# A change to a kernel

A Trainium2 kernel in Tile. Each change is traced through the code before it is run; then its result is given, and at the end why.

## The inputs

From the reference program:

~~~python
D_MODEL = 1024
BATCH = 1
SEQ = 512
DEPTH = 2
MEM_LEN = 256
GRID_W = 64
CHUNK = 128
Q_BLOCK = 128
EPS = 1e-6
GM_GROUPS = 4
GM_GROUP_DIM = 128
GM_WIDTH = GM_GROUPS * GM_GROUP_DIM
HEAD_DIM = 64
N_Q_HEADS = 8
N_KV_HEADS = 2
Q_PER_KV = N_Q_HEADS // N_KV_HEADS
ATT_WIDTH = N_Q_HEADS * HEAD_DIM
KV_WIDTH = N_KV_HEADS * HEAD_DIM
ROPE_THETA = 10000.0
MIX_WIDTH = GM_WIDTH + ATT_WIDTH
IN_WIDTH = 2 * GM_WIDTH + ATT_WIDTH + 2 * KV_WIDTH
SPLITS = (GM_WIDTH, 2 * GM_WIDTH, 2 * GM_WIDTH + ATT_WIDTH, 2 * GM_WIDTH + ATT_WIDTH + KV_WIDTH)
X_HEADS = 4
X_HEAD_DIM = D_MODEL // X_HEADS
N_EXPERTS = 16
EC_FACTOR = 2
EXPERT_FF = 1024
kernel_name = 'hybrid_gmlp_gqa_ec_encoder'
_drawn_inputs = setup_inputs
def setup_inputs(seed: int = 0) -> dict:
    key = jax.random.key(seed)
    ks = jax.random.split(key, 24)
    def nrm(k, shape, scale):
        return jax.random.normal(k, shape, jnp.float32) * scale
    def gain(k, shape):
        return 1.0 + 0.05 * jax.random.normal(k, shape, jnp.float32)
    L, D = DEPTH, D_MODEL
    return {
        'x': nrm(ks[0], (BATCH, SEQ, D), 1.0),
        'mem': nrm(ks[1], (BATCH, MEM_LEN, D), 1.0),
        'mix_norm_g': gain(ks[2], (L, D)),
        'w_in': nrm(ks[3], (L, D, IN_WIDTH), D ** -0.5),
        'gm_v_norm_g': gain(ks[4], (L, GM_WIDTH)),
        'gm_w_s': nrm(ks[5], (L, GM_GROUPS, CHUNK, CHUNK), CHUNK ** -0.5),
        'gm_b_s': gain(ks[6], (L, GM_GROUPS, CHUNK)),
        'q_norm_g': gain(ks[7], (L, HEAD_DIM)),
        'k_norm_g': gain(ks[8], (L, HEAD_DIM)),
        'branch_norm_g': gain(ks[9], (L, 2, GM_WIDTH)),
        'w_out': nrm(ks[10], (L, MIX_WIDTH, D), MIX_WIDTH ** -0.5),
        'xattn_norm_g': gain(ks[11], (L, D)),
        'mem_norm_g': gain(ks[12], (D,)),
        'xattn_w_q': nrm(ks[13], (L, D, D), D ** -0.5),
        'xattn_w_kv': nrm(ks[14], (L, D, 2 * D), D ** -0.5),
        'xattn_w_o': nrm(ks[15], (L, D, D), D ** -0.5),
        'ffn_norm_g': gain(ks[16], (L, D)),
        'w_router': nrm(ks[17], (L, D, N_EXPERTS), D ** -0.5),
        'w_gate': nrm(ks[18], (L, N_EXPERTS, D, EXPERT_FF), D ** -0.5),
        'w_up': nrm(ks[19], (L, N_EXPERTS, D, EXPERT_FF), D ** -0.5),
        'w_down': nrm(ks[20], (L, N_EXPERTS, EXPERT_FF, D), EXPERT_FF ** -0.5),
        'final_norm_g': gain(ks[21], (D,)),
    }
def setup_inputs(seed=0):
    import zlib
    import numpy as np
    out = dict(_drawn_inputs(seed))
    spreads = {}
    factors = {'xattn_norm_g': 5.971, 'mem_norm_g': 5.861, 'ffn_norm_g': 2.703}
    for name, (base, spread) in spreads.items():
        noise = np.random.default_rng([zlib.crc32(name.encode()), seed]).standard_normal(out[name].shape)
        drawn = base * np.exp(spread * noise) if base else spread * noise
        out[name] = jnp.asarray(drawn.astype(out[name].dtype))
    for name, factor in factors.items():
        out[name] = (out[name] * factor).astype(out[name].dtype)
    return out
~~~

## The kernel

This version passes the check below. Parts that the changes do not touch are left out, as marked.

~~~python
import functools
import itertools
import math
from contextlib import ExitStack
import numpy as np
import concourse.bass as bass
import concourse.mybir as mybir
F32 = mybir.dt.float32
F32R = mybir.dt.float32r
I32 = mybir.dt.int32
BF16 = mybir.dt.bfloat16
AF = mybir.ActivationFunctionType
ALU = mybir.AluOpType
AX = mybir.AxisListType
PSUM = bass.MemoryType.PSUM
P = 128
D = 1024
S = 512
L = 2
M = 256
TT = S // P
KD = D // P
NE = 16
CAP = 64
FF = 1024
NH = 8
EPS = 1e-6
class Pieces:
    def __init__(self, t):
        self.t, self.i = t, 0
    def tile(self, shape, dt, name, tag):
        i, n = self.i, shape[1]
        self.i = (i + n) % self.t.shape[1]
        return self.t[:, i:i + n]
def build(tc, a, out):
# ... lines 36 to 38 left out
    def pool(stack, name, bufs=1, **kw):
        return stack.enter_context(tc.tile_pool(name=name, bufs=bufs, reuse_waits="tile", **kw))
    base = pool(es, "base")
    wk = pool(es, "wk", 2)
    RD, RM = 4, 15
    kvp = pool(es, "kvp", 2, side="right")
    KV_FROM = 3
    ring, spare, loads = [None], [False], [0]
    ps = ent(tc.tile_pool(name="ps", bufs=4, space=PSUM))
    def bank(tag):
        return ps.tile([P, 512], F32, name=tag, tag=tag, bufs=4 if tag == "acc" else 2)
    turn = [0]
    def bank2():
        turn[0] ^= 1
        return bank("ms"[turn[0]])
    def slot(shape, dt, nm):
        loads[0] += 1
        if spare[0] and loads[0] % 8 == 0:
            return kvp.tile(shape, dt, name=nm, tag="k")
        return ring[0].tile(shape, dt, name=nm, tag="w")
    def load(src, b, c):
        t = slot([P, b, c], F32, "w")
        nc.sync.dma_start(t, src)
        return t
    def split_ps(p, hi, lo, col=None):
        if col is None:
            first = nc.scalar.activation(hi, p, AF.Copy)
            nc.vector.tensor_tensor(lo, p, hi.bitcast(F32), op=ALU.subtract)
        else:
            first = nc.scalar.activation(hi, p, AF.Copy, scale=col)
            nc.vector.scalar_tensor_tensor(lo, p, col, hi.bitcast(F32), op0=ALU.mult, op1=ALU.subtract)
        return first
    def mm3(o, lh, ll, rh, rl, start, stop):
        nc.tensor.matmul(o, lh, rh, start=start, stop=False)
        nc.tensor.matmul(o, lh, rl, start=False, stop=False)
        nc.tensor.matmul(o, ll, rh, start=False, stop=stop)
    def sumsq(dst, src, n):
        j = wk.tile([P, 512], BF16, name="junk", bufs=1)
        return nc.scalar.activation(j[:, 0:n], src, AF.Square, accum_out=dst)
    def rstd_from(dst, ssq, n, more=None):
        sh = list(ssq.shape)
        w = max(math.prod(sh[1:]), TT)
        if len(sh) == 2:
            v, t = (wk.tile([P, w], F32, name=nm, tag=f"{nm}{w}")[:, 0:sh[1]] for nm in ("nv", "nt"))
        else:
            v, t = (wk.tile(sh, F32, name=nm, tag=f"{nm}{w}") for nm in ("nv", "nt"))
        vec = nc.vector
        if more is None:
            vec.tensor_scalar(v, ssq, n * EPS, None, op0=ALU.add)
        else:
            vec.scalar_tensor_tensor(v, ssq, n * EPS, more, op0=ALU.add, op1=ALU.add)
        y = dst.bitcast(I32)
        vec.tensor_scalar(y, v.bitcast(I32), 1, None, op0=ALU.arith_shift_right)
        vec.tensor_scalar(y, y, -1, 0x5F3759DF, op0=ALU.mult, op1=ALU.add)
        vec.tensor_tensor(t, dst, dst, op=ALU.mult)
        vec.tensor_tensor(t, t, v, op=ALU.mult)
        vec.scalar_tensor_tensor(t, t, -10 / 3, t, op0=ALU.add, op1=ALU.mult)
        vec.scalar_tensor_tensor(dst, t, 5.0, dst, op0=ALU.add, op1=ALU.mult)
        c = 3 / 8 * n ** 0.5
        vec.scalar_tensor_tensor(t, dst, -9 / 128 * c, dst, op0=ALU.mult, op1=ALU.mult)
        vec.tensor_tensor(t, t, v, op=ALU.mult)
        return vec.scalar_tensor_tensor(dst, t, 1.5 * c, dst, op0=ALU.add, op1=ALU.mult)
    pe = [None]
    def warm(n, after):
        p = bank("acc")
        for _ in range(n):
            nosync(nc.tensor.matmul(p[:, 0:P], ident, ident, start=True, stop=True), after, "fills a wait")
    def x_stats():
        return (wk.tile([P, 2, TT], F32, name="ssq_x", tag="ssq_x"), wk.tile([P, TT], F32, name="r_x", tag="r_x"))
    def half_sumsq(ssq, t, half, src=None):
        return sumsq(ssq[:, half, t:t + 1], (x if src is None else src)[:, t, half * 512:(half + 1) * 512], 512)
    def tsl(t):
        return slice(t * P, (t + 1) * P)
    def nosync(after, before, why):
        tc.add_manual_dep(after.ins, before.ins.name,
                          mybir.DependencyInfo(mybir.DependencyClass.NoSync, mybir.DependencyReason.DATA), reason=why)
    WARM = (12, (2, 1, 1, 1, 1, 1, 1, 1), 4, 3)
    x = base.tile([P, TT, D], F32, name="x")
    xin = a["x"].rearrange("(t p) d -> p t d", p=P)
    nc.sync.dma_start(x[:, 0], xin[:, 0])
    ident = base.tile([P, P], F32, name="ident")
    nc.scalar.dma_start(ident, a["cst"][:, 0:P])
    cols = base.tile([P, 80], F32, name="cols")
    nc.scalar.dma_start(cols, a["cols"])
    rkc = base.tile([P, P + 1], F32, name="rkc")
    earlier, slots = rkc[:, 0:P], rkc[:, P:]
    wrt = base.tile([P, KD, L * NE], F32, name="wrt")
    sel = base.tile([P, L, NE], F32, name="sel")
    ones = base.tile([P, 1], F32, name="ones")
    nc.vector.memset(ones, 1.0)
    ones_b = base.tile([P, 64], BF16, name="ones_b")
    nc.vector.memset(ones_b, 1.0)
    C_MIX, C_XAT, C_FFN, C_BR, C_MEM, C_BS = 0, 16, 32, 48, 64, 72
    def col(base_, l, k):
        return cols[:, base_ + l * 8 + k:base_ + l * 8 + k + 1]
    def x_transposed(hs, t, halves=(0, 1), tag=None):
        for half in halves:
            p = bank(tag) if tag else bank2()
            for kk in range(4):
                k = half * 4 + kk
                nc.tensor.transpose(p[:, tsl(kk)], x[:, t, tsl(k)], ident)
            p3 = p.rearrange("p (k s) -> p k s", k=4)
            last = split_ps(p3, hs[half][0][:, :, tsl(t)], hs[half][1][:, :, tsl(t)])
        return last
    def aT_tiles(aTp):
        return [(aTp.tile([P, 4, S], F32R, name="ah", tag="aT"), aTp.tile([P, 4, S], F32R, name="al", tag="aT"))
                for _ in range(2)]
    def stream(wp, src, c0, width, gain=None):
        kp = 2048 // width
        n = 512 // width
        v = src.rearrange("(k p) c -> p k c", p=P)
        nk = v.shape[1]
        for k0 in range(0, nk, kp):
            wt = load(v[:, k0:k0 + kp, c0:c0 + width], kp, width)
            yield from split_w(wp, wt, k0, gain)
    def split_sb(src, hi, lo, eng):
        nc.scalar.activation(hi, src, AF.Copy)
        eng.tensor_tensor(lo, src, hi.bitcast(F32), op=ALU.subtract)
    def split_w(wp, wt, k0, gain=None, eng=None):
        kp, width = wt.shape[1], wt.shape[2]
        n = 512 // width
        for s0 in range(0, kp, n):
            hi = wp.tile([P, n, width], F32R, name="wh", tag="wh")
            lo = wp.tile([P, n, width], F32R, name="wl", tag="wl")
# ... lines 163 to 168 left out
            yield [(k0 + s0 + i, hi[:, i], lo[:, i]) for i in range(n)]
    def tok_group(wp, tag, aT, src, c0, width, evac, gain=None, post=None, mids=(), by=None, parts=None):
        mids = list(mids)
        banks = [bank(tag) if tag else bank2() for _ in range(TT)]
        nk = src.shape[0] // P
        def mm(part, t):
            for k, wh, wl in part:
                h, lo = aT[k // 4]
                mm3(banks[t][:, 0:width], h[:, k % 4, tsl(t)], lo[:, k % 4, tsl(t)], wh, wl, k == 0, k == nk - 1)
        held = []
# ... lines 179 to 197 left out
        for t in range(TT):
            evac(t, banks[t][:, 0:width])
    mem_src = a["mem"].rearrange("(t p) d -> p t d", p=P)
    def kv_tiles():
        spare[0] = False
        return kvp.tile([P, KD, M], F32, name="KT", tag="k"), kvp.tile([P, 2, D], F32, name="V", tag="k")
    rm = base.tile([P, 2], F32, name="rm")
    def mem_transposed(mem, mTh, mTl, first):
        if first:
            ssm = wk.tile([P, 2, 2], F32, name="ssm")
            for t in range(2):
                for half in range(2):
                    half_sumsq(ssm, t, half, mem)
            rstd_from(rm, ssm[:, 0], D, ssm[:, 1])
        for t in range(2):
            nc.vector.tensor_scalar(mem[:, t], mem[:, t], rm[:, t:t + 1], None, op0=ALU.mult)
        for k2 in range(KD // 2):
            p = bank2()
            for i in range(2):
                for t in range(2):
                    nc.tensor.transpose(p[:, tsl(i * 2 + t)], mem[:, t, tsl(2 * k2 + i)], ident)
            for i in range(2):
                k = 2 * k2 + i
                split_ps(p[:, i * M:(i + 1) * M], mTh[:, k], mTl[:, k], col(C_MEM, 0, k))
    def kv_stream(wp, l, q):
        return stream(wp, a["xattn_w_kv"][l], q * 512, 512)
    def k_group(wp, n, mTs, KT, parts):
        ac = [bank("acc") for _ in range(4)]
        for part in parts:
            for k, wh, wl in part:
                for c in range(4):
                    mm3(ac[c][:, 0:M], wh[:, tsl(c)], wl[:, tsl(c)], mTs[0][:, k], mTs[1][:, k], k == 0, k == KD - 1)
        for c in range(4):
            nc.scalar.copy(KT[:, n * 4 + c], ac[c][:, 0:M])
    def v_group(wp, n, mTs, V, parts):
        ac = [bank("acc") for _ in range(2)]
        for part in parts:
            for k, wh, wl in part:
                for c in range(2):
                    mm3(ac[c], mTs[0][:, k, tsl(c)], mTs[1][:, k, tsl(c)], wh, wl, k == 0, k == KD - 1)
        for c in range(2):
            nc.scalar.copy(V[:, c, n * 512:(n + 1) * 512], ac[c])
    class Final:
        def __init__(self):
            (a01, self.r), (b01, _) = x_stats(), x_stats()
            self.ssq = [a01[:, 0], a01[:, 1], b01[:, 0], b01[:, 1]]
            o = [slot([P, 2, D], F32, "o") for _ in range(2)]
            self.o = [o[t // 2][:, t % 2] for t in range(TT)]
        def load_gain(self):
            self.fg = slot([P, D], F32, "fg")
            nc.sync.dma_start(self.fg, a["fg"])
        def added(self, c0, cw, t):
            i = (0, 512, 768).index(c0)
            sumsq(self.ssq[i][:, t:t + 1], x[:, t, c0:c0 + cw], cw)
            if i == 2 and t in (0, TT - 1):
                self.scale(0 if t == 0 else 1, t + 1)
# ... lines 254 to 268 left out
    for l in range(L):
# ... lines 270 to 277 left out
        at = pool(s1, f"at{l}")
# ... lines 279 to 293 left out
        rows = at.tile([P, 768], F32, name="rows")
        nc.sync.dma_start(rows, a["rows"][:, l])
        wsT = at.tile([P, 4, P], F32, name="wsT")
        nc.sync.dma_start(wsT, a["wsT"][:, l * 4:(l + 1) * 4])
        rp = at.tile([P, 2, 2, TT, 64], F32, name="rp")
# ... lines 299 to 307 left out
        qd = at.tile([P, TT, 8, 64], F32, name="qd", tag="qd")
        kd = at.tile([P, TT, 2, 64], F32, name="kd")
        vv = at.tile([P, TT, P], F32, name="vv")
        sq = wk.tile([P, TT, 10], F32, name="sq")
        def qk_in(src, dst, nh, i, t, ssq):
            r = rx[:, t:t + 1]
            s3 = src.rearrange("p (h d) -> p h d", h=nh)
            raw = at.tile([P, 8, 64], F32, name="raw", tag="rj", bufs=3)[:, 0:nh]
            nc.scalar.activation(raw, s3, AF.Copy, scale=r)
            j = at.tile([P, 8, 64], F32, name="rj", tag="rj", bufs=3)[:, 0:nh]
# ... lines 318 to 321 left out
            t1 = at.tile([P, 8, 64], F32, name="rt", tag="rj", bufs=3)[:, 0:nh]
# ... lines 323 to 329 left out
        def kv_evac(t, b):
            qk_in(b[:, 0:P], kd[:, t], 2, 1, t, sq[:, t, 8:10])
            nc.scalar.activation(vv[:, t], b[:, P:M], AF.Copy, scale=rx[:, t:t + 1])
        banks = [bank2() for _ in range(TT)]
        parts = [[], []]
        def kv_mm(half, t):
            if t == 0:
                for part in split_w(wp, kv_w[half], half * 4, gmix):
                    parts[half] += part
            for k, wh, wl in parts[half]:
                h, lo = hT[half]
                mm3(banks[t][:, 0:256], h[:, k % 4, tsl(t)], lo[:, k % 4, tsl(t)], wh, wl, k == 0, k == KD - 1)
# ... lines 342 to 347 left out
        for half, t in seq:
            nosync(half_sumsq(ssq, t, half), last, "after the transposed tokens")
        rstd_from(rx, ssq[:, 0], D, ssq[:, 1])
        for t in range(TT):
            kv_evac(t, banks[t][:, 0:256])
        def pair_transposed(src, h):
            p = bank("m")
            for t in range(TT):
                nc.tensor.transpose(p[:, tsl(t)], src[:, t, h:h + 2].rearrange("p h d -> p (h d)"), ident)
            return p
        HALF = (slice(0, 64), slice(64, P))
        ks = []
        def k_scaled():
            rk = wk.tile([P, TT, 2], F32, name="rk")
            rstd_from(rk, sq[:, :, 8:10], 64)
            nc.vector.tensor_tensor(kd, kd, rk[:, :, :, None].broadcast_to([P, TT, 2, 64]), op=ALU.mult)
        kp = []
        def k_stack(i):
            if i == 0:
                kp.append(pair_transposed(kd, 0))
            p, own, other = kp[0], HALF[i], HALF[1 - i]
            kh = at.tile([P, S], F32R, name="kh", bufs=2)
            kl = at.tile([P, S], F32R, name="kl", bufs=2)
            split_ps(p[own], kh[own], kl[own])
            nc.scalar.activation(kh[other], p[own], AF.Copy)
            nc.vector.tensor_tensor(kl[other], p[own], kh[own].bitcast(F32), op=ALU.subtract)
            ks.append((kh, kl))
        def rest():
            pass
# ... lines 377 to 379 left out
        qsc = wk.tile([P, TT, 8], F32, name="qsc")
        rstd_from(qsc, sq[:, :, 0:8], 64)
        nqsc = wk.tile([P, TT, 8], F32, name="nqsc")
        nc.vector.tensor_scalar(nqsc, qsc, -0.125, None, op0=ALU.mult)
        nc.vector.tensor_scalar(qsc, qsc, 0.125, None, op0=ALU.mult)
        ath = atp.tile([P, 4, S], F32R, name="ath", tag="a2")
        atl = atp.tile([P, 4, S], F32R, name="atl", tag="a2")
        sqs = at.tile([P, S], F32, name="sqs")
        last_exp = [None]
        def q_stack(h):
            p = pair_transposed(qd, h)
            both = []
            for i in range(2):
                own, other = HALF[i], HALF[1 - i]
                qs = at.tile([P, S], F32R, name="qs", bufs=3)
                nc.scalar.activation(qs[own], p[own], AF.Copy)
                nc.vector.tensor_tensor(qs[other], p[own], qs[own].bitcast(F32), op=ALU.subtract)
                both.append(qs)
            return both
        def probs(h, qs, t):
# ... lines 400 to 403 left out
            m = wk.tile([P, 1], F32, name="m", bufs=4)
            nc.vector.tensor_reduce(m, s, axis=AX.X, op=ALU.max)
            nb = wk.tile([P, 1], F32, name="nb", bufs=4)
            nc.vector.tensor_tensor(nb, m, nqsc[:, t, h:h + 1], op=ALU.mult)
            pt = at.tile([P, S], F32, name="P", bufs=7)
            rs = wk.tile([P, 1], F32, name="rs", bufs=4)
            last_exp[0] = nc.scalar.activation(pt, s, AF.Exp, bias=nb, scale=qsc[:, t, h:h + 1], accum_out=rs)
            ri = wk.tile([P, 1], F32, name="ri", bufs=4)
# ... lines 412 to 414 left out
        def p_transposed(Ps, kt):
            p = bank("m")
            for t in range(TT):
                nc.tensor.transpose(p[:, tsl(t)], Ps[t][:, tsl(kt)], ident)
            o = at.tile([P, S], F32, name="PT", bufs=5)
            nc.scalar.copy(o, p)
            return o
        def pv_step(pv, hp, kt, pair):
            kvh = hp // 2
            for i in range(2):
                nc.tensor.matmul(pv[i * 64:(i + 1) * 64], vv[:, kt, kvh * 64:(kvh + 1) * 64], pair[i],
                                 start=kt == 0, stop=kt == TT - 1)
        def pv_out(pv, hp):
            if hp == 0:
                nc.scalar.activation(sqs, pv, AF.Square)
            else:
                sqt = at.tile([P, S], F32, name="sqt", tag="rj", bufs=3)
                nc.scalar.activation(sqt, pv, AF.Square)
                nc.gpsimd.tensor_tensor(sqs, sqs, sqt, op=ALU.add)
            split_ps(pv, ath[:, hp], atl[:, hp], col(C_BR, l, 4 + hp))
# ... lines 435 to 453 left out
        v = at.tile([P, TT, S], F32, name="v")
        u = at.tile([P, TT, S], F32, name="u", tag="qd")
        ssv = wk.tile([P, TT], F32, name="ssv")
        tok_group(wp, "acc", hT, w_in, 512, 512,
                  lambda t, b: nc.vector.tensor_scalar(v[:, t], b, rx[:, t:t + 1], None, op0=ALU.mult), gmix)
        def gelu(dst, src, **kw):
            g = nc.scalar.activation(dst, src, AF.Gelu_apprx_tanh, **kw)
            nosync(g, last_exp, "one table switch")
# ... lines 462 to 465 left out
        rv = wk.tile([P, TT], F32, name="rv")
# ... lines 467 to 470 left out
        r_at = wk.tile([P, TT], F32, name="r_at")
# ... lines 472 to 475 left out
        def out_proj(tag, pair, r0, n, r, **kw):
            def evac(t, b):
                xs_ = x[:, t, n * 512:(n + 1) * 512]
                nc.vector.scalar_tensor_tensor(xs_, b, r[:, t:t + 1], xs_, op0=ALU.mult, op1=ALU.add)
            tok_group(wp, tag, [pair], a["w_out"][l][r0:r0 + 512], n * 512, 512, evac, **kw)
        ssg = wk.tile([P, TT], F32, name="ssg")
        r_gm = wk.tile([P, TT], F32, name="r_gm")
        gmh = aTp.tile([P, 4, S], F32R, name="gmh", tag="aT")
        gml = aTp.tile([P, 4, S], F32R, name="gml", tag="aT")
# ... lines 485 to 496 left out
        for t in range(TT):
            sumsq(ssg[:, t:t + 1], u[:, t], 512)
        rstd_from(r_gm, ssg, 512)
        s1.close()
        out_proj("acc", (ath, atl), 512, 0, r_at)
        out_proj("acc", (ath, atl), 512, 1, r_at)
        if l == 0:
            mTs = [atp.tile([P, KD, M], F32R, name="mT", tag="a2") for _ in range(2)]
            mem_transposed(load(mem_src, 2, D), *mTs, first=True)
            KT, V = kv_tiles()
        out_proj("acc", (gmh, gml), 0, 0, r_gm)
        s3 = ExitStack()
        xb = pool(s3, f"xb{l}")
        hT = [(aTp.tile([P, 4, S], F32R, name="ah", tag="aT"), aTp.tile([P, 4, S], F32R, name="al", tag="aT")),
              (xb.tile([P, 4, S], F32R, name="ah1", tag="ah1"), xb.tile([P, 4, S], F32R, name="al1", tag="al1"))]
        ssq, rx = x_stats()
        def x1_done(half):
            def f(t):
                x_transposed(hT, t, (half,))
                half_sumsq(ssq, t, half)
            return f
# ... lines 518 to 520 left out
        xsc = wk.tile([P, TT], F32, name="xsc")
        nc.vector.tensor_scalar(xsc, rx, 1.0 / 16.0, None, op0=ALU.mult)
        nxsc = wk.tile([P, TT], F32, name="nxsc")
# ... lines 524 to 527 left out
        qh = xb.tile([P, KD, S], F32R, name="qh")
        ql = xb.tile([P, KD, S], F32R, name="ql")
        def q_group(n):
            ac = [bank("acc") for _ in range(4)]
            for part in stream(wp, a["xattn_w_q"][l], n * 512, 512, (C_XAT, l)):
                for k, wh, wl in part:
                    h, lo = hT[k // 4]
                    for c in range(4):
                        mm3(ac[c], wh[:, tsl(c)], wl[:, tsl(c)], h[:, k % 4], lo[:, k % 4], k == 0, k == KD - 1)
            for c in range(4):
                split_ps(ac[c], qh[:, n * 4 + c], ql[:, n * 4 + c])
        def scores(hp):
            Ps, kk = [], []
            for i in range(2):
                h = 2 * hp + i
                hi = xb.tile([P, 2, M], F32R, name="kh", bufs=2)
                lo = xb.tile([P, 2, M], F32R, name="kl", bufs=2)
                split_ps(KT[:, 2 * h:2 * h + 2], hi, lo)
                kk.append((hi, lo))
            for t in range(TT):
# ... lines 548 to 553 left out
                m = wk.tile([P, 2], F32, name="m2", bufs=4)
                nc.vector.tensor_reduce(m, s.rearrange("p (i m) -> p i m", i=2), axis=AX.X, op=ALU.max)
                nb = wk.tile([P, 2], F32, name="nb2", bufs=4)
                nc.vector.tensor_scalar(nb, m, nxsc[:, t:t + 1], None, op0=ALU.mult)
                pt = xb.tile([P, 2, M], F32, name="P", bufs=8)
                rs = wk.tile([P, 2], F32, name="rs2", bufs=4)
# ... lines 560 to 562 left out
                ri = wk.tile([P, 2], F32, name="ri2", bufs=4)
# ... lines 564 to 576 left out
        for hp, Ps in ((0, P0), (1, P1)):
            oh = aTp.tile([P, 4, S], F32R, name="oh", tag="aT")
            ol = aTp.tile([P, 4, S], F32R, name="ol", tag="aT")
            for i in range(2):
                h = 2 * hp + i
                Vh = xb.tile([P, 2, M], F32R, name="Vh", tag="kh", bufs=2)
                Vl = xb.tile([P, 2, M], F32R, name="Vl", tag="kl", bufs=2)
                split_ps(V[:, :, h * M:(h + 1) * M], Vh, Vl)
                PT = []
                pp = xb.tile([P, 4, S], F32R, name="PT4", tag=("ah1", "al1")[i])
# ... lines 587 to 604 left out
        def o_evac(n):
            def f(t, b):
                w = 256 if n and t == TT - 1 else 512
                for c in range(0, 512, w):
                    xs_ = x[:, t, n * 512 + c:n * 512 + c + w]
                    nc.vector.tensor_tensor(xs_, b[:, c:c + w], xs_, op=ALU.add)
            return f
# ... lines 612 to 615 left out
        lgA = wk.tile([P, TT, NE], F32, name="lgA", bufs=1)
        xt2 = pool(dense, f"x2t{l}", 2)
        x2t = {}
        def x2_transposed(t, half):
            x2t[t, half] = xt2.tile([P, 4, P], F32, name="x2t")
            nq = 2 if half and t == TT - 1 else 1
            w = 4 // nq
            for q in range(nq):
# ... lines 624 to 627 left out
                if nq == 2:
                    dst = wk.tile([P, 1], F32, name="m", bufs=4) if q == 0 else ssq[:, 1, t:t + 1]
                    j = wk.tile([P, 512], BF16, name="junk", bufs=1)[:, 0:w * P]
# ... lines 631 to 639 left out
        def x2_logits(t, half):
            for kk in range(4):
                pe[0] = nc.tensor.matmul(plg[kk * 32:(kk + 1) * 32, tsl(t)], wrt[:, half * 4 + kk], x2t[t, half][:, kk],
                                         start=True, stop=True)
            if half == 1:
                lgp[t] = (xt2.tile([P, P], F32, name="lgp", bufs=1) if t < TT - 1 else
                          xt2.tile([P, 4, P], F32, name="lg3", tag="x2t")[:, 0])
                nc.scalar.copy(lgp[t], plg[:, tsl(t)])
            elif t == TT - 1:
                lgp[0] = xt2.tile([P, 4, P], F32, name="lg0", tag="x2t")
                nc.scalar.copy(lgp[0], plg.rearrange("p (t s) -> p t s", t=TT))
        def x2_summed(t, half):
            pe[0] = nc.tensor.matmul(pl[:, half, t], lgp[t] if half else lgp[0][:, t], sel[:, l], start=True, stop=True)
        def half0_summed():
            for t in range(TT):
                x2_summed(t, 0)
            nc.scalar.copy(lgA, pl[:, 0])
        def x2_done(t):
            x2_transposed(t, 1)
            if t > 1:
                x2_summed(t - 2, 1)
            if t > 0:
                x2_logits(t - 1, 1)
# ... lines 663 to 671 left out
        ext = pool(mo, f"ext{l}", 2)
        mp = pool(mo, f"mo{l}")
        lg = mp.tile([P, TT, NE], F32, name="lg", tag="hs0")
        sm = wk.tile([P, TT], F32, name="sm")
        aff = mp.tile([P, TT, NE // 2, 3], F32, name="aff")
        def bc(v):
            return v[:, :, None].broadcast_to([P, TT, NE])
# ... lines 679 to 690 left out
        def rank_rows(pr):
            ab = [mp.tile([P, S], F32, name="ab", tag=f"hs{e}") for e in range(2)]
            n = 2 if pr == 0 else 1
            for e in range(2):
                for h in range(n):
                    p, w = bank2(), TT // n
                    for t in range(h * w, (h + 1) * w):
                        pe[0] = nc.tensor.transpose(p[:, tsl(t - h * w)],
                                                    aff[:, t, pr, 1 + e:2 + e].broadcast_to([P, P]), ident)
                    (nc.vector.tensor_copy if h and e == 0 else nc.scalar.copy)(
                        ab[e][:, h * w * P:(h + 1) * w * P], p[:, 0:w * P])
            return ab
        last_oS, last_xg = [None], [None]
        def rank_compare(pr, e, ab):
            res = []
            for j in range(TT):
                c = mp.tile([P, S + P], BF16, name="cmp", bufs=4)
# ... lines 708 to 712 left out
                if pr == 0 and e == 0 and j < 3:
                    if j == 0:
                        tie = mp.tile([P, 3, P], BF16, name="tie", tag="xkl", bufs=2)
# ... lines 716 to 725 left out
        def rank_count(pr, e, cs, fill=()):
# ... lines 727 to 735 left out
            if e == 1:
                oSs[pr] = mp.tile([P, S], F32R, name="oS", bufs=2)
                p = cnt.pop(pr)
                for h in range(2 if pr == 0 else 1):
                    hs_ = slice(h * M, S if pr else (h + 1) * M)
                    last_oS[0] = nc.vector.tensor_scalar(oSs[pr][:, hs_], p[:, hs_], slots, None, op0=ALU.is_equal)
        wg_, wu_, wd_ = a["w_gate"][l], a["w_up"][l], a["w_down"][l]
        def wload(src, e, k0, c0, cw=512, kw=4):
            if not xs and c0 > 0 and k0 == 4 and e % 2 and src is not wd_:
                t = ext.tile([P, 4, 512], F32, name="w", tag="x")
                nc.sync.dma_start(t, src[e].rearrange("(k p) c -> p k c", p=P)[:, k0:k0 + 4, c0:c0 + cw])
                return t
            return load(src[e].rearrange("(k p) c -> p k c", p=P)[:, k0:k0 + kw, c0:c0 + cw], kw, cw)
        rsl = mp.tile([P, 8], F32, name="rsl")
        gx = mp.tile([P, 8], F32, name="gx")
        def slot_scalars(pr, oG):
            p = bank2()
            for t in range(TT):
                nc.tensor.matmul(p[:, 0:3], oG[:, t].bitcast(F32), aff[:, t, pr], start=t == 0, stop=t == TT - 1)
            nc.vector.tensor_copy(rsl[:, pr:pr + 1], p[:, 0:1])
            for e in range(2):
                sl = slice(e * 64, (e + 1) * 64)
                nc.vector.tensor_copy(gx[sl, pr:pr + 1], p[sl, 1 + e:2 + e])
        def gather(pr, src):
            split = {}
            def split_tokens(c):
                f = slice(c * M, (c + 1) * M)
                split[c] = []
                early = pr == 0 and c == 1
                for i in range(2):
                    kw = [dict(tag=f"hT{i}"), dict(tag=f"hs{i}")] if early else [dict(bufs=2)] * 2
                    xkh = mp.tile([P, 2, M], F32R, name="xkh", **kw[0])
                    xkl = mp.tile([P, 2, M], F32R, name="xkl", **kw[1])
                    hi = nc.scalar.activation(xkh, src[i][:, :, f], AF.Copy)
                    eng = nc.vector if early else nc.gpsimd
                    lo = eng.tensor_tensor(xkl, src[i][:, :, f], xkh.bitcast(F32), op=ALU.subtract)
                    if early:
                        nosync(lo, last_oS[0], "not waited for yet")
                    elif pr == 0 and c == 2:
                        nosync(hi, last_xg[0], "not waited for yet")
                    split[c].append((xkh, xkl))
            if pr == 0:
                split_tokens(0)
                split_tokens(1)
            oG = mp.tile([P, TT, P], F32R, name="oG")
            n = 2 if pr == 0 else 1
            for h in range(n):
                p, w = bank2(), TT // n
                for t in range(w):
                    pe[0] = nc.tensor.transpose(p[:, tsl(t)], oSs[pr][:, tsl(h * w + t)].bitcast(F32), ident)
                nc.scalar.copy(oG[:, h * w:(h + 1) * w], p[:, 0:w * P].rearrange("p (t s) -> p t s", t=w))
            if pr == 0:
                warm(WARM[3], pe[0])
            xT = mp.tile([P, KD, P], F32, name="xT")
            def gathered(c, between=None):
                if c not in split:
                    split_tokens(c)
                p = bank2()
                for t in range(TT):
                    xkh, xkl = split[c][t // 2]
                    nc.tensor.matmul(p[:, 0:M], oG[:, t], xkh[:, t % 2], start=t == 0, stop=False)
                    nc.tensor.matmul(p[:, 0:M], oG[:, t], xkl[:, t % 2], start=False, stop=t == TT - 1)
                    if between is not None and t == 2:
                        between()
                xg = mp.tile([P, M], F32, name="xg", **(dict(tag="cmp", bufs=4) if pr == 0 and c == 1 else {}))
                last_xg[0] = nc.scalar.copy(xg, p[:, 0:M])
                return xg
            def turned(c, xg):
                p = bank2()
                for i in range(2):
                    nc.tensor.transpose(p[:, tsl(i)], xg[:, tsl(i)], ident)
                g2 = cols[:, C_FFN + l * 8 + 2 * c:C_FFN + l * 8 + 2 * c + 2]
                nc.vector.tensor_tensor(xT[:, 2 * c:2 * c + 2], p[:, 0:M].rearrange("p (i s) -> p i s", i=2),
                                        g2[:, :, None].broadcast_to([P, 2, P]), op=ALU.mult)
            def step(c, more=None):
                xg = gathered(c)
                if more is None:
                    return turned(c, xg)
                turned(more, gathered(more, lambda: turned(c, xg)))
            return oG, xT, step
        warm(WARM[0], pe[0])
        ab = rank_rows(0)
        for e in range(2):
            cs = rank_compare(0, e, ab)
            rank_count(0, e, cs, WARM[1])
        warm(WARM[2], pe[0])
        oG, xT, step = gather(0, (x[:, 0:2], x[:, 2:4]))
        xs = []
        for pr in range(NE // 2):
            ee = (2 * pr, 2 * pr + 1)
            rs1 = rsl[:, pr:pr + 1]
            q = pr + 1
            todo = [[] for _ in range(9)]
            rr, cc, gg = [], {}, []
            def later(i, f, *args):
                todo[i].append(functools.partial(f, *args))
            if q < NE // 2:
                later(0, lambda: rr.extend(rank_rows(q)))
                for e in range(2):
                    later(e, lambda e: cc.update({e: rank_compare(q, e, rr)}), e)
                    later(e + 1, lambda e: rank_count(q, e, cc[e]), e)
                later(3, lambda: gg.extend(gather(q, xs)))
                for c in range(4):
                    later(4 + c, lambda c: gg[2](c), c)
                later(7, lambda: slot_scalars(q, gg[0]))
            def between(i):
                for f in todo[i]:
                    f()
            hTs = [None, None]
            def hidden(n, ga, ua):
                hs = mp.tile([P, 512], F32, name="hs", tag=f"hs{n}")
                nc.scalar.activation(hs, ga, AF.Silu, scale=rs1)
                nc.vector.scalar_tensor_tensor(hs, ua, rs1, hs, op0=ALU.mult, op1=ALU.mult)
                return hs
            def hidden_transposed(n, hs):
                p = bank2()
                for j in range(4):
                    nc.tensor.transpose(p[:, tsl(j)], hs[:, tsl(j)], ident)
                hTs[n] = mp.tile([P, 4, P], F32, name=f"hT{n}")
                nc.vector.tensor_copy(hTs[n], p.rearrange("p (j s) -> p j s", j=4))
            def scatter(c0, cw, y):
                yh = mp.tile([P, 512], F32R, name="yh", tag="xkh", bufs=2)[:, 0:cw]
                yl = mp.tile([P, 512], F32R, name="yl", tag="xkl", bufs=2)[:, 0:cw]
                split_ps(y, yh, yl, gx[:, pr:pr + 1])
                def add():
                    for t in range(TT):
                        o = bank2()[:, 0:cw]
                        nc.tensor.matmul(o, oSs[pr][:, tsl(t)], yh, start=True, stop=False)
                        nc.tensor.matmul(o, oSs[pr][:, tsl(t)], yl, start=False, stop=True)
                        xs_ = x[:, t, c0:c0 + cw]
                        nc.vector.tensor_tensor(xs_, o, xs_, op=ALU.add)
                        if final is not None:
                            final.added(c0, cw, t)
                return add
            hss = []
            for n in range(2):
                acc = [bank("acc") for _ in range(2)]
                for k0 in (0, 4):
                    ws = {(gi, e): wload(src, ee[e], k0, n * 512) for e in range(2) for gi, src in enumerate((wg_, wu_))}
                    if pr == 0 and n == 0:
                        step(0, 1) if k0 == 0 else step(2)
                    for gi in range(2):
                        for k in range(k0, k0 + 4):
                            if pr == 0 and n == 0 and gi == 0 and k == 5:
                                step(3)
                            for e in range(2):
                                nc.tensor.matmul(acc[gi][e * 64:(e + 1) * 64], xT[:, k, e * 64:(e + 1) * 64],
                                                 ws[gi, e][:, k - k0], start=k == 0, stop=k == KD - 1)
                    if n == 1 and k0 == 0:
                        hidden_transposed(0, hss[0])
                    between(2 * n + k0 // 4)
                    if pr == 0 and n == 0 and k0 == 4:
                        slot_scalars(0, oG)
                    if pr == 0 and n == 1 and k0 == 4:
                        for i in range(2):
                            xs.append(ext.tile([P, 2, D], F32, name="xs", tag="x"))
# ... lines 892 to 895 left out
            for n, (c0, cw) in enumerate(parts):
                y = bank("acc")[:, 0:cw]
                for k0, kw in ((0, 4), (4, 4)) if n < 2 else ((0, 4), (4, 2), (6, 2)):
                    wd = [wload(wd_, ee[e], k0, c0, cw, kw) for e in range(2)]
                    for k in range(k0, k0 + kw):
                        for e in range(2):
                            nc.tensor.matmul(y[e * 64:(e + 1) * 64], hTs[k // 4][:, k % 4, e * 64:(e + 1) * 64],
                                             wd[e][:, k - k0], start=k == 0, stop=k == KD - 1)
                    if n == 0 and k0 == 0:
                        hidden_transposed(1, hss[1])
                    if n < 2:
                        between(4 + 2 * n + k0 // 4)
                    if n > 0 and k0 == 0:
                        add()
                if final is not None and n + 1 == len(parts):
                    final.load_gain()
                add = scatter(c0, cw, y)
            add()
            between(8)
            if gg:
                oG, xT, step = gg
            if l + 1 < L and KV_FROM <= pr < KV_FROM + 4:
                n = pr - KV_FROM
                if n == 0:
                    mTs = [slot([P, KD, M], F32R, "mT") for _ in range(2)]
                    kvw = Pieces(slot([P, 4, 512], F32R, "wkv"))
                    KT, V = kv_tiles()
                    mem_transposed(load(mem_src, 2, D), *mTs, first=False)
                (k_group if n < 2 else v_group)(kvw, n % 2, mTs, KT if n < 2 else V, kv_stream(kvw, l + 1, n))
# ... lines 925 to 927 left out
    es.close()
_BIG = ("w_in", "w_out", "xattn_w_q", "xattn_w_kv", "xattn_w_o", "w_gate", "w_up", "w_down")
def host_arrays(inp):
    f = np.float32
    g = {k: np.asarray(v) for k, v in inp.items()}
    arr = {k: np.ascontiguousarray(g[k]) for k in _BIG}
    arr["x"] = np.ascontiguousarray(g["x"].reshape(S, D))
    arr["mem"] = np.ascontiguousarray(g["mem"].reshape(M, D))
    def cols(v):
        return v.reshape(-1, P).T
    arr["cols"] = np.ascontiguousarray(np.concatenate(
        [cols(g["mix_norm_g"]), cols(g["xattn_norm_g"]), cols(g["ffn_norm_g"]), cols(g["branch_norm_g"]),
         cols(g["mem_norm_g"]), cols(g["gm_b_s"])], axis=1))
    qk = []
    for l in range(L):
        for v in (g["q_norm_g"][l], g["k_norm_g"][l]):
            qk += [v, v.reshape(32, 2)[:, ::-1].reshape(64)]
    row = np.stack([np.concatenate([g["gm_v_norm_g"][l]] + qk[4 * l:4 * l + 4]) for l in range(L)])
    arr["rows"] = np.ascontiguousarray(np.broadcast_to(row, (P,) + row.shape))
    arr["fg"] = np.ascontiguousarray(np.broadcast_to(g["final_norm_g"], (P, D)))
    arr["wsT"] = np.ascontiguousarray(g["gm_w_s"].transpose(3, 0, 1, 2).reshape(P, L * 4, P))
    arr["wrt"] = np.ascontiguousarray(g["w_router"].reshape(L, KD, P, NE).transpose(2, 1, 0, 3).reshape(P, KD, L * NE))
    arr["sel"] = np.ascontiguousarray(np.tile(np.eye(32, dtype=f), (4, 1)).reshape(P, L, NE))
    t = np.arange(S)
    fr = np.exp((-math.log(10000.0) * np.arange(16, dtype=f) / f(16)).astype(f)).astype(f)
    ang = np.concatenate([(t // 64).astype(f)[:, None] * fr, (t % 64).astype(f)[:, None] * fr], axis=1)
    c, s = np.cos(ang).astype(f), np.sin(ang).astype(f)
    c2 = np.repeat(c, 2, axis=1)
    s2 = np.stack([-s, s], axis=-1).reshape(S, 64)
    rope = np.stack([c2, s2]).reshape(2, TT, P, 64).transpose(2, 0, 1, 3)
    arr["rope"] = np.ascontiguousarray(rope.astype(f))
    arr["cst"] = np.concatenate([np.eye(P, dtype=f), np.triu(np.ones((P, P), f), 1),
                                 (np.arange(P, dtype=f) % CAP)[:, None]], axis=1)
    return arr
def kernel(**inputs):
# ... lines 963 to 967 left out
    a = {k: nc.dram_tensor("i_" + k, v.shape, mybir.dt.from_np(v.dtype), kind="ExternalInput").ap()
         for k, v in arr.items()}
    out = nc.dram_tensor("o_x", (S, D), F32, kind="ExternalOutput").ap()
# ... lines 971 to 975 left out
~~~

## The check

Each version is built for the chip and then run in the instruction-level simulator with its race detector on. The run must end, and the outputs must be finite and agree with the reference within bounds. A version can fail by a data race, a semaphore race, a deadlock, NaN or inf, wrong values, a read of memory that it has not written, or a refusal by the build. The simulator fills memory that was never written with NaN and refuses most reads of bytes that still belong to an earlier tile. Tile gives a tile its slot at its first write; tiles of one tag take their slots in the order in which the code first writes them, while other ready work may be reordered; a deadlock over slots is found when the kernel is built. The race detector takes semaphore waits and drains, with what follows from them, as order. Queue order serves between TensorE's matmuls and transposes, except in the row-tile case below; on another engine it does not order a compute instruction's write after an earlier compute instruction's read, whatever the distance. It also counts as data races, when nothing orders them, two engines on one PSUM bank and 32-partition quadrant, reads included; two matmuls from different row tiles of one tiling mode into one bank and quadrant; and two Pool instructions in which different Q7 cores both read or both write the same 16 partitions, the cores being counted from each operand's start partition. A wait on an engine's compute instruction covers its earlier compute instructions. Most reads of SBUF or PSUM bytes last written under another tensor's name are refused, padding included.

## Change 1, to the kernel above

~~~diff
--- before.py
+++ after.py
@@ -25,13 +25,6 @@
 FF = 1024
 NH = 8
 EPS = 1e-6
-class Pieces:
-    def __init__(self, t):
-        self.t, self.i = t, 0
-    def tile(self, shape, dt, name, tag):
-        i, n = self.i, shape[1]
-        self.i = (i + n) % self.t.shape[1]
-        return self.t[:, i:i + n]
 def build(tc, a, out):
     nc = tc.nc
     es = ExitStack()
@@ -112,7 +105,7 @@
     def nosync(after, before, why):
         tc.add_manual_dep(after.ins, before.ins.name,
                           mybir.DependencyInfo(mybir.DependencyClass.NoSync, mybir.DependencyReason.DATA), reason=why)
-    WARM = (12, (2, 1, 1, 1, 1, 1, 1, 1), 4, 3)
+    WARM = (10, (2, 1, 1, 1, 1, 1, 1, 1), 2, 1)
     x = base.tile([P, TT, D], F32, name="x")
     xin = a["x"].rearrange("(t p) d -> p t d", p=P)
     nc.sync.dma_start(x[:, 0], xin[:, 0])
@@ -202,23 +195,23 @@
         spare[0] = False
         return kvp.tile([P, KD, M], F32, name="KT", tag="k"), kvp.tile([P, 2, D], F32, name="V", tag="k")
     rm = base.tile([P, 2], F32, name="rm")
-    def mem_transposed(mem, mTh, mTl, first):
-        if first:
-            ssm = wk.tile([P, 2, 2], F32, name="ssm")
+    def mem_stats(mem):
+        ssm = wk.tile([P, 2, 2], F32, name="ssm")
+        for t in range(2):
+            for half in range(2):
+                half_sumsq(ssm, t, half, mem)
+        rstd_from(rm, ssm[:, 0], D, ssm[:, 1])
+    def mem_scaled(mem, eng):
+        for t in range(2):
+            eng.tensor_scalar(mem[:, t], mem[:, t], rm[:, t:t + 1], None, op0=ALU.mult)
+    def mem_turned(mem, mTs, k2):
+        p = bank2()
+        for i in range(2):
             for t in range(2):
-                for half in range(2):
-                    half_sumsq(ssm, t, half, mem)
-            rstd_from(rm, ssm[:, 0], D, ssm[:, 1])
-        for t in range(2):
-            nc.vector.tensor_scalar(mem[:, t], mem[:, t], rm[:, t:t + 1], None, op0=ALU.mult)
-        for k2 in range(KD // 2):
-            p = bank2()
-            for i in range(2):
-                for t in range(2):
-                    nc.tensor.transpose(p[:, tsl(i * 2 + t)], mem[:, t, tsl(2 * k2 + i)], ident)
-            for i in range(2):
-                k = 2 * k2 + i
-                split_ps(p[:, i * M:(i + 1) * M], mTh[:, k], mTl[:, k], col(C_MEM, 0, k))
+                nc.tensor.transpose(p[:, tsl(i * 2 + t)], mem[:, t, tsl(2 * k2 + i)], ident)
+        for i in range(2):
+            k = 2 * k2 + i
+            split_ps(p[:, i * M:(i + 1) * M], mTs[0][:, k], mTs[1][:, k], col(C_MEM, 0, k))
     def kv_stream(wp, l, q):
         return stream(wp, a["xattn_w_kv"][l], q * 512, 512)
     def k_group(wp, n, mTs, KT, parts):
@@ -502,7 +495,11 @@
         out_proj("acc", (ath, atl), 512, 1, r_at)
         if l == 0:
             mTs = [atp.tile([P, KD, M], F32R, name="mT", tag="a2") for _ in range(2)]
-            mem_transposed(load(mem_src, 2, D), *mTs, first=True)
+            mem = load(mem_src, 2, D)
+            mem_stats(mem)
+            mem_scaled(mem, nc.vector)
+            for k2 in range(KD // 2):
+                mem_turned(mem, mTs, k2)
             KT, V = kv_tiles()
         out_proj("acc", (gmh, gml), 0, 0, r_gm)
         s3 = ExitStack()
@@ -741,11 +738,15 @@
                     last_oS[0] = nc.vector.tensor_scalar(oSs[pr][:, hs_], p[:, hs_], slots, None, op0=ALU.is_equal)
         wg_, wu_, wd_ = a["w_gate"][l], a["w_up"][l], a["w_down"][l]
         def wload(src, e, k0, c0, cw=512, kw=4):
-            if not xs and c0 > 0 and k0 == 4 and e % 2 and src is not wd_:
-                t = ext.tile([P, 4, 512], F32, name="w", tag="x")
-                nc.sync.dma_start(t, src[e].rearrange("(k p) c -> p k c", p=P)[:, k0:k0 + 4, c0:c0 + cw])
-                return t
             return load(src[e].rearrange("(k p) c -> p k c", p=P)[:, k0:k0 + kw, c0:c0 + cw], kw, cw)
+        def first_load(src, k0, c0):
+            if not xs and c0 > 0 and k0 == 6:
+                t = ext.tile([P, 2, 2, 512], F32, name="w", tag="x")
+            else:
+                t = slot([P, 2, 2, 512], F32, "w")
+            for e in range(2):
+                nc.sync.dma_start(t[:, e], src[e].rearrange("(k p) c -> p k c", p=P)[:, k0:k0 + 2, c0:c0 + 512])
+            return t
         rsl = mp.tile([P, 8], F32, name="rsl")
         gx = mp.tile([P, 8], F32, name="gx")
         def slot_scalars(pr, oG):
@@ -821,6 +822,47 @@
         warm(WARM[2], pe[0])
         oG, xT, step = gather(0, (x[:, 0:2], x[:, 2:4]))
         xs = []
+        plan = {}
+        def planned(step, f, *args):
+            plan.setdefault(divmod(step, 8), []).append(functools.partial(f, *args))
+        if l + 1 < L:
+            kv = {}
+            def kv_start():
+                kv["mT"] = [slot([P, KD, M], F32R, "mT") for _ in range(2)]
+                kv["hi"] = slot([P, KD, M], F32R, "wkv")
+                kv["out"] = kv_tiles()
+                kv["mem"] = load(mem_src, 2, D)
+            def kv_load(u):
+                kv["w"] = slot([P, KD, M], F32R, "wkv")
+                v = a["xattn_w_kv"][l + 1].rearrange("(k p) c -> p k c", p=P)
+                nc.sync.dma_start(kv["w"].bitcast(F32), v[:, :, u * M:(u + 1) * M])
+            def kv_split(k0):
+                for k in range(k0, k0 + 4, 2):
+                    w, hi = kv["w"][:, k:k + 2], kv["hi"][:, k:k + 2]
+                    split_ps(w.bitcast(F32), hi, w)
+            def kv_products(u):
+                mh, ml = kv["mT"]
+                ac = [bank("acc") for _ in range(2)]
+                for k in range(KD):
+                    wh, wl = kv["hi"][:, k], kv["w"][:, k]
+                    for c in range(2):
+                        if u < 4:
+                            mm3(ac[c][:, 0:M], wh[:, tsl(c)], wl[:, tsl(c)], mh[:, k], ml[:, k], k == 0, k == KD - 1)
+                        else:
+                            mm3(ac[c][:, 0:M], mh[:, k, tsl(c)], ml[:, k, tsl(c)], wh, wl, k == 0, k == KD - 1)
+                for c in range(2):
+                    dst = kv["out"][0][:, 2 * u + c] if u < 4 else kv["out"][1][:, c, (u - 4) * M:(u - 3) * M]
+                    nc.scalar.copy(dst, ac[c][:, 0:M])
+            step0 = 8 * KV_FROM
+            planned(step0, kv_start)
+            planned(step0 + 1, lambda: mem_scaled(kv["mem"], nc.gpsimd))
+            for k2 in range(KD // 2):
+                planned(step0 + 2 + k2, lambda k2: mem_turned(kv["mem"], kv["mT"], k2), k2)
+            for u in range(8):
+                planned(step0 + 4 + 4 * u, kv_load, u)
+                planned(step0 + 5 + 4 * u, kv_split, 0)
+                planned(step0 + 6 + 4 * u, kv_split, 4)
+                planned(step0 + 7 + 4 * u, kv_products, u)
         for pr in range(NE // 2):
             ee = (2 * pr, 2 * pr + 1)
             rs1 = rsl[:, pr:pr + 1]
@@ -839,7 +881,7 @@
                     later(4 + c, lambda c: gg[2](c), c)
                 later(7, lambda: slot_scalars(q, gg[0]))
             def between(i):
-                for f in todo[i]:
+                for f in todo[i] + plan.get((pr, i), []):
                     f()
             hTs = [None, None]
             def hidden(n, ga, ua):
@@ -871,16 +913,23 @@
             for n in range(2):
                 acc = [bank("acc") for _ in range(2)]
                 for k0 in (0, 4):
-                    ws = {(gi, e): wload(src, ee[e], k0, n * 512) for e in range(2) for gi, src in enumerate((wg_, wu_))}
-                    if pr == 0 and n == 0:
-                        step(0, 1) if k0 == 0 else step(2)
-                    for gi in range(2):
-                        for k in range(k0, k0 + 4):
-                            if pr == 0 and n == 0 and gi == 0 and k == 5:
-                                step(3)
+                    if pr == 0:
+                        parts = [(gi, (k1, k1 + 1), first_load(src, k1, n * 512))
+                                 for k1 in (k0, k0 + 2) for gi, src in enumerate((wg_, wu_))]
+                    else:
+                        pairs = [[wload(src, e, k0, n * 512) for src in (wg_, wu_)] for e in ee]
+                        parts = [(gi, range(k0, k0 + 4), [pairs[e][gi] for e in range(2)]) for gi in range(2)]
+                    for i, (gi, ks, ws) in enumerate(parts):
+                        if pr == 0 and n == 0 and i % 2 == 0:
+                            if k0 + i == 0:
+                                step(0, 1)
+                            elif k0 > 0:
+                                step(k0 // 2 + i // 2)
+                        for k in ks:
                             for e in range(2):
-                                nc.tensor.matmul(acc[gi][e * 64:(e + 1) * 64], xT[:, k, e * 64:(e + 1) * 64],
-                                                 ws[gi, e][:, k - k0], start=k == 0, stop=k == KD - 1)
+                                w = ws[:, e, k - ks[0]] if pr == 0 else ws[e][:, k - ks[0]]
+                                nc.tensor.matmul(acc[gi][e * 64:(e + 1) * 64], xT[:, k, e * 64:(e + 1) * 64], w,
+                                                 start=k == 0, stop=k == KD - 1)
                     if n == 1 and k0 == 0:
                         hidden_transposed(0, hss[0])
                     between(2 * n + k0 // 4)
@@ -914,17 +963,11 @@
             between(8)
             if gg:
                 oG, xT, step = gg
-            if l + 1 < L and KV_FROM <= pr < KV_FROM + 4:
-                n = pr - KV_FROM
-                if n == 0:
-                    mTs = [slot([P, KD, M], F32R, "mT") for _ in range(2)]
-                    kvw = Pieces(slot([P, 4, 512], F32R, "wkv"))
-                    KT, V = kv_tiles()
-                    mem_transposed(load(mem_src, 2, D), *mTs, first=False)
-                (k_group if n < 2 else v_group)(kvw, n % 2, mTs, KT if n < 2 else V, kv_stream(kvw, l + 1, n))
             oSs.pop(pr)
         mo.close()
         rst.close()
+        if l + 1 < L:
+            KT, V = kv["out"]
     es.close()
 _BIG = ("w_in", "w_out", "xattn_w_q", "xattn_w_kv", "xattn_w_o", "w_gate", "w_up", "w_down")
 def host_arrays(inp):
~~~

### Trace

1. The hunks in order.
   - `Pieces` is removed.
   - `WARM` has smaller counts.
   - `mem_transposed` becomes `mem_stats`, `mem_scaled` and `mem_turned`.
   - Layer 0 calls these three in turn.
   - `wload` loses its `ext` branch. `first_load` adds [P,2,2,512] tiles, by `slot` or under `ext` tag "x".
   - `plan`, `kv_start`, `kv_load`, `kv_split` and `kv_products` spread layer 1's K and V over steps 24 to 59. They use ring tag "w", kvp tag "k" and PSUM "acc".
   - `between` also runs `plan`.
   - The gate/up loop runs from `parts`.
   - The block after `between(8)` goes, and `KT, V = kv["out"]` is read after the loop.

2. Removed names and warm-ups. `Pieces` was used only by the removed block. `warm` takes plain counts, and its matmuls write an "acc" bank that nothing reads. `rm` is still written by `mem_stats` in layer 0 before any `mem_scaled`. These close.

3. Layer 0 memory path. Squares, `rstd_from`, the vector scaling, then four `mem_turned` calls keep the old order. The k indices 0..7 are all written. No change in effect.

4. `first_load` for pr 0. For n=0, k1 = 0, 2, 4, 6 times two sources gives 8 `slot` calls. For n=1, k1 = 0, 2, 4 gives 6 `slot` calls, and k1 = 6 gives two `ext` tiles while `xs` is empty. A tile is 2*2*512*4 = 8192 bytes, the size of the others. The two DMAs fill both `t[:, e]` halves, and the matmul reads `ws[:, e, k - ks[0]]` with index 0 or 1. The two `xs` tiles come later and wait for those two. This closes.

5. Are the `xT` chunks ready? At k0=0, i=0, `step(0, 1)` writes chunks 0 and 1, which are k 0..3. At k0=4, i=0 gives `step(2)` for k 4, 5, and i=2 gives `step(3)` for k 6, 7. At k0=0, i=2 no branch fires. Every chunk is turned before its matmul. Each `acc[gi]` gets start at k=0 and stop at k=7, with the two experts in different quadrants. For pr>0, `pairs[e][gi]` and `range` indexing give the former weights. The name `parts` is reused by the down loop; its defining line is left out, and the printed place between the loops can hold it.

6. Do the planned steps all run? `step0` = 24, which is (3,0). Scaling is at (3,1), turning at (3,2) to (3,5). For u=0, load is at 28 = (3,4), splits at 29 and 30, products at 31 = (3,7). For u=4 the products are at 47 = (5,7). For u=7, load is at 56 = (7,0) and products at 59 = (7,3). `between` reaches 0..7 in each pair, so all run. The turning ends at step 29, before products at 31.

7. Values and races in the K/V code. `w` is one 256-column slice. For u<4 the outputs go to `KT` rows 2u+c; for u>=4 to V columns (u-4)*256, with token chunk c. Both match the weight columns u*256. `split_ps(w.bitcast(F32), hi, w)` reads `w` on ScalarE, then VectorE overwrites `w` in place with the low part. That is a two-tensor op, which has no 2-port mode by the Trainium skill's VectorE page, so each element is read before its own write. `hi` is rewritten only after the preceding products in code order, and the tile dependencies carry that wait. `mem_scaled` on Pool touches SBUF only, on the same partitions in and out.

8. PSUM "acc" has four banks. At (5,3), gate/up hold two and the products take two. At (5,7), one is held for `y`. They fit only if the products' copies can finish.

9. Who owns the slots of `mT` and `hi`? `kv_start` calls `slot` three times before `kv_tiles`, and only `kv_tiles` runs `spare[0] = False`. `slot` contains `if spare[0] and loads[0] % 8 == 0: return kvp.tile(... tag="k")`. Tag "k" has two slots, which KT and V need. Can one of the three long-lived tiles take number 0 mod 8?

10. Count from the printed lines, with N0 the loads made before layer 0's experts. Old pr 0: 4+4+4+2 = 14 gate/up and 8 down, 22 in all. Old pr 1..3: 24 each. The old three slots were N0+95, N0+96 and N0+97. New pr 0 also makes 22, pr 1 and 2 make 48, and pr 3 makes 4 before `between(0)`. The new three are N0+75, N0+76 and N0+77. The residues have moved by four.

11. N0 itself. `w_in` q, v and u blocks at width 512 take 2 each, 6. `out_proj` takes 1 for each of four calls, 4. `mem` is 1. `kv_stream` takes four groups of 2, 8. `xattn_w_q` takes 4, and `xattn_w_o`, a 1024-row matrix in two halves, takes 4. That is 27. The `kv_w` loads are left out: two halves of [P,4,256] make 2, or one [P,8,256] tile makes 1. So N0 is 29 or 28. The q, u, last `out_proj` and `xattn_w_o` calls are partly unprinted too, so this is an inference from shapes.

12. With N0=29 the old numbers were 124, 125, 126, none a multiple of 8, which agrees with the passing kernel. The new are 104, 105, 106, and 104 = 13*8. With N0=28 the new are 103, 104, 105, again a hit. Either way one `mT` tile goes under tag "k" if `spare[0]` is true.

13. Is `spare[0]` true then? The line that sets it is left out. It starts False, and the reset in `kv_tiles` serves only if it was set earlier. The experts of layer 0, when KT and V of that layer are dead, are the natural place, but an unprinted line decides it.

14. Follow the hit. `mT` is first written at (3,2) and takes one "k" slot. `KT` is written by the copies at (3,7) and takes the other. `V` is first written by the copies of u=4 at (5,7). `KT` is read by layer 1, so it stays. `mT` is read by `kv_products(7)` at (7,3), so its release follows that. The u=4 copies cannot get V's slot, so their two "acc" banks stay held. The u=5 products can fill the other two, and their copies also write V. No "acc" bank is left for the expert matmuls or for products 6 and 7, so `mT` is never released. The cycle is closed: V waits for `mT`, whose last reader waits behind V's copies.

15. Ring room otherwise. Two `mT`, `hi` and `w` leave about 11 of 15 slots if `RM` is the ring depth, against 8 weight tiles per group. No second deadlock shows.

16. Weighing. The arithmetic, indices, banks and races close. The one fault found is the moved slot number in `kv_start`, which puts a long-lived tile in one of the two slots that KT and V need. It does not depend on the schedule, and the build would find it. The remaining doubt is the unprinted setting of `spare[0]` and the exact N0. The forecast is a slot deadlock.

Verdict before the run: it deadlocks (chance of passing: 25 in 100).

### Result

The version deadlocked.

~~~text
DeadlockException: Deadlock detected!
Tile V_5206 (needed by I-6623, InstTensorCopy from kernel.py::855) is waiting for a slot of tag 'k' of pool 'kvp' (bufs=2); all of that tag's slots are held by KT_5205, mT_5202.
Tile acc_6891 (needed by I-6896, InstMatmult from kernel.py::951) is waiting for a slot of tag 'acc' (without tag= or offset=, a tile's tag is its name) of pool 'ps' (bufs=4); all of that tag's slots are held by acc_6573, acc_6574, acc_6836, acc_6837.
Tile wkv_7176 (needed by I-7177, InstDMACopy from kernel.py::838) is waiting for a slot of tag 'w' of pool 'ringm0' (bufs=15); all of that tag's slots are held by mT_5203, w_6892, w_6894, w_6936, w_6938, w_6980, w_6982, w_7035, w_7037, w_7152, w_7154, w_7156, w_7158, wkv_5204, wkv_6934.
If the tiles on a line above must be live at the same time, raise bufs= for their tag or give some of them another tag.
  line 1014, in kernel: with tile.TileContext(nc) as tc:
~~~

## Trying a fix

Step 14 found this cycle. `mT_5202`, the first tile that `kv_start` takes, holds one "k" slot of `kvp`; `KT_5205` holds the other, and `V_5206` waits. The waits for `acc_6891` and `wkv_7176` follow. `kv_tiles()` has to clear `spare[0]` before any `slot` call.

~~~diff
--- before.py
+++ after.py
@@ -829,7 +829,7 @@
             kv = {}
             def kv_start():
+                kv["out"] = kv_tiles()
                 kv["mT"] = [slot([P, KD, M], F32R, "mT") for _ in range(2)]
                 kv["hi"] = slot([P, KD, M], F32R, "wkv")
-                kv["out"] = kv_tiles()
                 kv["mem"] = load(mem_src, 2, D)
             def kv_load(u):
~~~

Both `mT` tiles and `hi` now go to the ring, so `KT` and `V` own the two "k" slots. The ring then holds at most two `mT`, `hi` and `w` beside a group of 8 weight tiles, 12 of 15. "acc" needs at most four banks. Load numbers stay as they were. The remaining risk is a race or value fault that the build stopped short of, or shifted slots in layer 1. Chance of passing: 85 in 100.

The patched version was refused by the build.

~~~text
DOES NOT COMPILE: [INTERNAL_ERROR] [NCC_INLA001] Unhandled exception with message: === BIR verification failed ===
Reason: Instruction output is consumed by FP32r matmult I-5567 but is not rounded to FP32r
Instruction: I-5411
Opcode: DMACopy
Instruction Source: (DMACopy: I-5411)Source Kernel "kernel:"File "kernel.py",line 838
Output index: 0
Argument AP:
Access Pattern: [[2048,128],[256,8],[1,256]]
Offset: 0
Memory Location: {wkv_5410}@SB<0,106464>(128x8192)#Internal DebugInfo: <wkv_5410||[128, 8, 256]>
[cut]
~~~

### A second try, on top of the first

The first fault is gone: scheduling ends, and the compiler now shows a second fault that the deadlock hid. Output 0 of the DMA I-5411, from `kv_load` at line 838, is `wkv_5410`, [128, 8, 256]. `kv_load` declares that tile F32R and fills it with raw words through `bitcast(F32)`. `kv_split` then puts the low part over them, and `kv_products` passes the same tile to the matmul as `wl`. The refusal names the unrounded DMA as a writer of the matmul's tile, in spite of the later overwrite; the message is cut after that. The change's in-place split set this off; the old `split_w` filled separate tiles. A repair needs an F32 load tile and a low tile written only by the split. `hi` and `mT` already have rounding writers alone.

~~~diff
--- before.py
+++ after.py
@@ -832,18 +832,19 @@
                 kv["mT"] = [slot([P, KD, M], F32R, "mT") for _ in range(2)]
                 kv["hi"] = slot([P, KD, M], F32R, "wkv")
+                kv["lo"] = slot([P, KD, M], F32R, "wkv")
                 kv["mem"] = load(mem_src, 2, D)
             def kv_load(u):
-                kv["w"] = slot([P, KD, M], F32R, "wkv")
+                kv["w"] = slot([P, KD, M], F32, "wkv")
                 v = a["xattn_w_kv"][l + 1].rearrange("(k p) c -> p k c", p=P)
-                nc.sync.dma_start(kv["w"].bitcast(F32), v[:, :, u * M:(u + 1) * M])
+                nc.sync.dma_start(kv["w"], v[:, :, u * M:(u + 1) * M])
             def kv_split(k0):
                 for k in range(k0, k0 + 4, 2):
-                    w, hi = kv["w"][:, k:k + 2], kv["hi"][:, k:k + 2]
-                    split_ps(w.bitcast(F32), hi, w)
+                    w, hi, lo = (kv[nm][:, k:k + 2] for nm in ("w", "hi", "lo"))
+                    split_ps(w, hi, lo)
             def kv_products(u):
                 mh, ml = kv["mT"]
                 ac = [bank("acc") for _ in range(2)]
                 for k in range(KD):
-                    wh, wl = kv["hi"][:, k], kv["w"][:, k]
+                    wh, wl = kv["hi"][:, k], kv["lo"][:, k]
                     for c in range(2):
                         if u < 4:
~~~

The matmuls now read `hi` and `lo`, which only the split writes, and the DMA fills a plain F32 tile. The ring holds two `mT`, `hi`, `lo` and `w` beside 8 weight tiles, 13 of 15, with no larger pool. The extra `slot` call shifts later load numbers by one, which can matter only in layer 1, where `kvp` likely has no other long-lived users. A fault that the refusal hid remains the main risk. Chance of passing: 85 in 100.

The patched version passed the check.

The run confirms the separate low tile: the patched version, not run on a chip, passes with the spread schedule kept. The patch cures both faults and gives up the in-place low part, at the cost of one more long-lived ring slot. "can matter only in layer 1" rests on left-out settings of `spare[0]`; there `Final` also takes long-lived tiles by `slot`. No run tested the second try's hunks without the first. The ring counts of both tries leave out `mem`, which `kv_start` also takes from the ring and `mem_turned` reads until step 29. Nor is "at most" 12 a bound: loads for later groups take free slots too, as the 12 `w` tiles in the deadlock message show.

## Why change 1 failed

Tile frees a tag's slot only after its tile's last use, which the list of held slots in the message bears out; that `slot` picks the pool by a running count stands in the code. Before the change nothing but the count protected these tiles. With N0 = 29, the long-lived requests were numbers 124, 125 and 126, none a multiple of 8, so they stayed in the ring although `kv_tiles()` came after them.

The second fault has another rule, shown by the compiler's refusal: in this kernel, what an FP32r matmul reads must come from writers that round to FP32r. The refusal points at the DMA although a vector instruction later writes over the same words, so a rounding write on top does not clear the tile. Before the change `split_w` kept its F32 source in one tile and its F32R halves, both of them pieces of `kvw`, in another, and that separation met the rule.

On a chip. The build stops while the instructions are being ordered, so no program exists and nothing reaches a chip.

The trace in hindsight. The forecast of a slot deadlock was right, by the real cause, and steps 9, 10 and 14 decided it. Step 15 is false in "Two `mT`, `hi` and `w` leave about 11 of 15 slots": in the failing version one `mT` is in `kvp`, so the ring holds three of these four tiles and 12 slots remain, as many as the `w` tiles that the message lists.

Step 7 checked the in-place split for overlap and values and did not ask whether every writer of the F32R tile rounds; step 16's "The one fault found" therefore left a second one, which showed once the deadlock was gone. Steps 11 to 13 rested on left-out lines. The result settles that `spare[0]` was true and, since the earlier of the two `mT` tiles was the one under tag "k", that N0 fits 29 and not 28. The patched version leaves the load numbers up to `hi` as step 10 counted them.

To carry over. When a change adds or moves tile requests through a helper that picks a pool by a running count, recount which request hits the special case, and check whether a long-lived tile takes a slot that later tiles of that tag need before it is released. When a change reuses a tile in place or gives it a new writer, check every writer of that tile against the dtype rule of its readers.
